# A change to a kernel

A Trainium2 kernel in raw Bass. Each change is traced through the code before it is run; then its result is given, and at the end why.

## The inputs

From the reference program:

~~~python
D_MODEL = 1024
BATCH = 1
SEQ = 1024
DEPTH = 1
DEC_BATCH = 8
DEC_SEQ = 8
PAST_LEN = 512
PAGE_SIZE = 128
D_MIX = D_MODEL
D_SSM = D_MIX // 2
D_ATTN = D_MIX - D_SSM
SSM_GROUP = 16
N_SSM_GROUPS = D_SSM // SSM_GROUP
SSM_STATE = 64
DT_MIN = 1e-3
DT_MAX = 1e-1
HEAD_DIM = 64
N_HEADS = D_ATTN // HEAD_DIM
D_IN = D_SSM + 3 * D_ATTN + N_HEADS
Q_BLOCK = 128
N_EXPERTS = 64
TOP_K = 6
N_EXPERT_GROUPS = 8
TOPK_GROUPS = 4
D_EXPERT = 256
D_SHARED = 256
ROUTED_SCALE = 2.5
MOE_BLOCK = 128
EPS = 1e-6
kernel_name = 'hymba_s5_fox_moe_adaln_step'
~~~

The reference program's inputs, by name, type and shape:

~~~text
x_prompt: float32 [1, 1024, 1024]
x_sample: float32 [8, 8, 1024]
c_prompt: float32 [1, 1024]
c_sample: float32 [8, 1024]
cache_k: float32 [1, 40, 128, 8, 64]
cache_v: float32 [1, 40, 128, 8, 64]
cache_logf: float32 [1, 40, 128, 8]
state_ssm_re: float32 [1, 8, 32, 64]
state_ssm_im: float32 [1, 8, 32, 64]
page_table: int32 [8, 4]
w_ada: float32 [1, 1024, 6144]
b_ada: float32 [1, 6144]
g_norm1: float32 [1, 1024]
w_in: float32 [1, 1024, 2056]
b_fgate: float32 [1, 8]
ssm_lambda_re: float32 [1, 32, 64]
ssm_lambda_im: float32 [1, 32, 64]
ssm_log_step: float32 [1, 32]
ssm_b_re: float32 [1, 32, 64, 16]
ssm_b_im: float32 [1, 32, 64, 16]
ssm_c_re: float32 [1, 32, 16, 64]
ssm_c_im: float32 [1, 32, 16, 64]
ssm_d: float32 [1, 32, 16]
w_glu: float32 [1, 512, 512]
b_glu: float32 [1, 512]
g_ssm_out: float32 [1, 512]
g_attn_out: float32 [1, 512]
w_out: float32 [1, 1024, 1024]
g_norm2: float32 [1, 1024]
w_router: float32 [1, 1024, 64]
router_bias: float32 [1, 64]
w_exp_gate: float32 [1, 64, 1024, 256]
w_exp_up: float32 [1, 64, 1024, 256]
w_exp_down: float32 [1, 64, 256, 1024]
w_sh_gate: float32 [1, 1024, 256]
w_sh_up: float32 [1, 1024, 256]
w_sh_down: float32 [1, 256, 1024]
g_final: float32 [1024]
w_ada_final: float32 [1024, 2048]
b_ada_final: float32 [2048]
~~~

## The kernel

This version passes the check below. Parts that the changes do not touch are left out, as marked.

~~~python
from contextlib import ExitStack
import numpy as np
import concourse.bass as bass
from concourse import mybir
ALU = mybir.AluOpType
ACT = mybir.ActivationFunctionType
F32 = mybir.dt.float32
BF16 = mybir.dt.bfloat16
I32 = mybir.dt.int32
AX = mybir.AxisListType
P = 128
D = 1024
KD = D // P
SEQ = 1024
CH = 8
NC_ = SEQ // CH
NSEQ = 8
NS = NSEQ * CH
T = SEQ + NS
NT = 9
H = 8
DH = 64
DA = H * DH
KA = DA // P
G = 32
GP = G // 2
GI = 16
NST = 64
PAGES = 4
PAGE = 128
PAST = PAGES * PAGE
E = 64
TOPK = 6
TOPG = 4
FE = 256
SCALE_ROUTED = 2.5
EPS = 1e-6
NM = 9
NADG = 4
KPER = 2
NPIECE = 4
NEG = -1e30
MAGIC = 12582912.0
MAXPAIR = (T * TOPK // P + E + 1) // 2
GU_RING = 6
DOWN_RING = 5
MAXBLK = 128
LANE = 32
CAPS = (10, 9, 9, 8, 8, 7) + (6,) * 5 + (5,) * 11 + (4,) * 8 + (3,) * 16 + (2,) * 14 + (1,) * 4
TWO_PI = 2.0 * np.pi
C1 = 6.28125
C2 = TWO_PI - C1
PI_SAFE = 3.1415925
IN_COLS = DA + 3 * DA + H
def rows(t):
    return P if t < 8 else NS
def sorted_rounds():
    left = {m: [r for r in range(E) if CAPS[r] % 4 == m] for m in range(4)}
    items = [[r] for r in left[0]]
    while left[1] and left[3]:
        items.append([left[3].pop(0), left[1].pop()] if CAPS[left[3][0]] > 4 else [left[1].pop(0), left[3].pop()])
    for m in (1, 2):
        while len(left[m]) > 1:
            items.append([left[m].pop(0), left[m].pop()])
    assert not (left[1] + left[2] + left[3]) and sum(CAPS) % 4 == 0
    length = lambda it: -(-sum(CAPS[r] for r in it) // 4)
    last = [it for it in items if len(it) < length(it) and len(it) == 1]
    rest = [it for it in items if it not in last]
    spread = []
    for sign, shift in ((1, 0.2), (-1, 0.7), (0, 0.5)):
        same = [it for it in rest if (length(it) > len(it)) - (length(it) < len(it)) == sign]
        spread += [((i + shift) / len(same), it) for i, it in enumerate(same)]
    order, rounds = [], []
    for it in [it for _, it in sorted(spread)] + last:
        a, cap_a = len(order), CAPS[it[0]]
        order += it
        rounds += [[(0, 4, a, 4 * i)] for i in range(cap_a // 4)]
        if len(it) == 2:
            n, m = cap_a % 4, CAPS[it[1]] % 4
            low, high = (n, a, cap_a - n), (m, a + 1, 0)
            if n < m:
                low, high = high, low
            rounds.append([(0, low[0], *low[1:]), (low[0], n + m, *high[1:])])
            rounds += [[(0, 4, a + 1, m + 4 * i)] for i in range(CAPS[it[1]] // 4)]
    return order, rounds
ORDER, ROUNDS = sorted_rounds()
NR = len(ROUNDS)
LAST_ROUND = [max(b for b, gs in enumerate(ROUNDS) if any(g[2] == k for g in gs)) for k in range(E)]
assert NR % 2 == 0
def col_tiles(b):
    gs = ROUNDS[b]
    if len(gs) == 1 or gs[0][1] == 2 and gs[1][1] == 4:
        return [g[:3] for g in gs]
    return [(lane, lane + 1, g[2]) for g in gs for lane in range(g[0], g[1])]
class Slots:
    def __init__(self, filled, drained):
        self.filled, self.drained = filled, drained
        self.count = [0] * len(filled)
        self.use = {}
    def fill(self, pe, key, s):
        if self.count[s]:
            pe.wait_ge(self.drained[s], self.count[s])
        self.count[s] += 1
        self.use[key] = (s, self.count[s])
    def full(self, ins, key):
        ins.then_inc(self.filled[self.use[key][0]], 1)
    def wait_full(self, eng, key):
        s, n = self.use[key]
        eng.wait_ge(self.filled[s], n)
    def empty(self, ins, key):
        ins.then_inc(self.drained[self.use[key][0]], 1)
    def wait_empty(self, eng, key):
        s, n = self.use[key]
        eng.wait_ge(self.drained[s], n)
def hymba_program(nc, ap, out):
    ctx = ExitStack()
    with ctx:
        def sem(name):
            return ctx.enter_context(nc.semaphore(name))
        arena_t = ctx.enter_context(nc.sbuf_tensor("arena", [P, 48928], F32))
        tail_t = ctx.enter_context(nc.sbuf_tensor("tail", [P, 4280], F32))
        psum = ctx.enter_context(nc.psum_tensor("psum", [P, 8, 512], F32))
        h2_dram = nc.dram_tensor("h2_rows", (T, D), F32, kind="Internal").ap()
        x1_dram = nc.dram_tensor("x1_tiles", (P, NT * D), F32, kind="Internal").ap()
        y_dram = nc.dram_tensor("moe_rows", (2 * (T + P), D), F32, kind="Internal").ap()
        def arena(at, *shape, dt=F32, parts=P):
            n = int(np.prod(shape))
            v = arena_t[0:parts, at:at + (n if dt != BF16 else (n + 1) // 2)]
            if dt != F32:
                v = v.bitcast(dt)
            names = "abcd"[:len(shape)]
            if len(shape) > 1:
                v = v.rearrange(f"p ({' '.join(names)}) -> p {' '.join(names)}", **dict(zip(names[1:], shape[1:])))
            return v
        tail_at = [0]
        def small(*shape, dt=F32, parts=P):
            n = int(np.prod(shape))
            n4 = n if dt != BF16 else (n + 1) // 2
            at = tail_at[0]
            tail_at[0] += n4
            assert tail_at[0] <= 4280, tail_at
            v = tail_t[0:parts, at:at + n4]
            if dt != F32:
                v = v.bitcast(dt)
            names = "abcd"[:len(shape)]
            if len(shape) > 1:
                v = v.rearrange(f"p ({' '.join(names)}) -> p {' '.join(names)}", **dict(zip(names[1:], shape[1:])))
            return v
        slot = [psum[:, 0:2, :].rearrange("p a b -> p (a b)"), psum[:, 2:4, :].rearrange("p a b -> p (a b)")] + [psum[:, b, :] for b in range(4, 8)]
        slots = Slots([sem(f"slot_filled{i}") for i in range(6)], [sem(f"slot_drained{i}") for i in range(6)])
        ident = small(P)
        iota_row = small(P)
        iota_part = small(1)
        ones_col = small(1)
        pack_t = small(100)
        mod_t = small(64, NM)
        a1 = small(KD, NM)
        a2 = small(KD, NM)
        af = small(KD, NM)
        tri = small(P, dt=BF16)
        ones_b = small(P, dt=BF16)
        rstd = small(NT)
        ssq = small(NT)
        x_buf = small(2, D)
        x_buf_at = tail_at[0] - 2 * D
        hT = arena(0, KD, T)
        ada_w = arena(8704, 2, KPER, 4 * 512)
        U = arena(8704, G, NC_ + NSEQ)
        Hp = arena(13056, 2, GP, NC_ + 1)
        w_u = arena(17184, KD, 512)
        S = arena(17184, 2, GP, NC_ + NSEQ)
# ... lines 172 to 179 left out
        BP = arena(25632, 2, GP, 8, GI)
        u8 = arena(25632, G, CH, GI, parts=NSEQ)
        CP = arena(29728, 2, GP, 9, GI)
        BS = arena(34336, GP, 2, 2, NST)
        M = arena(38432, G, P)
# ... lines 185 to 228 left out
        v_new = arena(45600, 2, DA, parts=CH)
        head_mask = arena(47712, DA, parts=NS)
        o_masked = arena(48224, DA, parts=NS)
        lf_pages = x_buf.rearrange("p a b -> p (a b)")[:, 0:256].rearrange("p (j n) -> p j n", j=PAGES)
        lf_s = x_buf.rearrange("p a b -> p (a b)")[0:NS, 256:776]
        c_s = x_buf.rearrange("p a b -> p (a b)")[0:NS, 776:1296]
        sel_seq = x_buf.rearrange("p a b -> p (a b)")[0:NS, 1296:1808].rearrange("p (b n) -> p b n", b=NSEQ)
        sel_row = x_buf.rearrange("p a b -> p (a b)")[0:NS, 1808:1928]
        new_mask = x_buf.rearrange("p a b -> p (a b)")[0:NS, 1928:1936]
        same_tok = x_buf.rearrange("p a b -> p (a b)")[0:NS, 1936:1944]
        s_one = x_buf.rearrange("p a b -> p (a b)")[0:NS, 1944:1952]
        causal = small(P)
        att_one = small(16)
        w_out = arena(21536, KD, D)
        oT = arena(0, KA, T)
        h2T = arena(4352, KD, T)
        x1 = arena(39200, NT, D)
        gate_rows = arena(29728, 2, D)
        h2_tok = arena(31776, 2, D)
        w_router = arena(33824, KD, E)
        a8 = small(2, GP)
        b_fg = small(1, parts=H)
        rstd_y = small(NT)
        pages_t = small(NSEQ * PAGES, parts=1).bitcast(I32)
        y = arena(21536, CH, G, GI)
        y8 = arena(25632, CH, G, GI, parts=NSEQ)
        sq_junk = arena(13056, D)
        fin_out = arena(47648, 2, 2 * P)
        sig = arena(45600, 2, 512)
        lf_b = x_buf.rearrange("p a b -> p (a b)")[0:H, 0:T]
        lf_c = arena(39200, T, parts=H)
        lf_tok = arena(40288, NT * H)
        c_tok = arena(40432, CH * H)
        sq_o = arena(8704, DA)
        sq_x1 = arena(4352, D)
        gate_s = arena(9216, KD, NS)
        fin_s_cols = arena(19456, 3, KD, NS)
        h2_row = arena(0, 2, D)
        sh_gu = arena(13056, KD, 2 * FE)
        sh_d = arena(17152, 2, D)
        gu_ring = arena(4096, GU_RING, 2, KD * FE)
        down_ring = [arena(28672, 2 * D)] + [arena(39200 + 2 * D * i, 2 * D) for i in range(DOWN_RING - 1)]
        x_rows = arena(0, 2, D)
        xTs = arena(2048, 2, KD, P)
        y_buf = arena(31776, 2, D)
        sh_g = arena(33824, 2, FE)
        sh_u = [arena(19200, FE), arena(4096, FE)]
        e_g = sh_g
        h_row = arena(48416, 2, FE)
        scores = arena(34336, NT, E)
        biased = arena(34912, NT, E)
        masked = arena(35488, NT, E)
        sel_f = arena(36064, NT, E)
        rank = arena(36640, NT, E)
        sort8 = arena(37216, NT, 8, 8)
        sel_b = arena(37792, NT, E, dt=BF16)
        g_score = arena(38080, NT, 8)
        g_left = arena(38152, NT, 8)
        top8 = arena(38224, NT, 8)
        cnt = arena(38296, E)
        nblk = arena(38360, E)
        ends = arena(38424, E)
        below = arena(38488, E)
        r_bias = arena(38552, E)
        blk_expert = arena(38616, 1)
        blk_base = arena(38617, 1)
        blk_tmp = arena(38618, 1)
        pad_row = arena(38619, 1)
        denom = arena(38620, NT)
        n_pairs_t = arena(38629, 1, parts=1).bitcast(I32)
        slot_cols = arena(38716, 2, 5)
        slot_v = arena(38636, 3)
        g_idx = arena(38644, 2).bitcast(I32)
        s_idx = arena(38646, 2).bitcast(I32)
        blk_rank = arena(38832, 2, 2, NT)
        tok_cols = arena(38736, 2, NT, 10, dt=BF16)
        onehot = arena(34336, 2, NT, P, dt=BF16)
        xb = x_buf.rearrange("p a b -> p (a b)")
        tok_all = xb[:, 0:1440].bitcast(BF16).rearrange("p (t e c) -> p t e c", t=NT, e=E)
        base_t = xb[:, 1440:1568]
        expert_i = xb[0:1, 1568:1696].bitcast(I32)
        sorted_i = arena(35488, E, parts=1).bitcast(I32)
        cap_row = arena(35552, E)
# ... lines 312 to 330 left out
        CHUNKS = [(0, 512), (512, 1024), (1024, T)]
        ATT = [(i, h) for h in range(H) for i in range(8)]
        N_PACK = 45
        N_PHYS = ap["cache_k"].shape[1]
        GLU_TILES = (range(0, 8), range(8, 9), range(0))
        CB_AT = 3
        def pt_keys(it):
            return range(0, ATT[it][0] + 1, 4)
        def groups_of(q):
            return range(8 * (q // 2) + q % 2, 8 * (q // 2 + 1), 2)
        def y_tile(t):
            return y[:, t].rearrange("p g i -> p (g i)")
        def square_y(act, i):
            n, m = divmod(i, KA)
            c0, c1 = CHUNKS[n]
            act.wait_ge(ys_ready, i + 1)
            if n and m == 0:
                slots.wait_full(act, ("SS", n - 1))
            act.activation(sq[:, m, 0:c1 - c0], ysT[:, m, c0:c1], ACT.Square).then_inc(sq_ready, 1)
# ... lines 350 to 402 left out
        (ones_set, fg_exp, ss_root, smp_pool, gate_ready, rows_stored, o_done, o_sq, x1_ready, x1_sq, xn2_ready, rstd2_ready, h2_ready, scores_ready,
         sh_gu_out, sh_h, ys2_ready, routed, blocks_ready, table_ready, shared_stored, ld_rb, ld_shared, idx_mm, turned, gu_done,
         ht_turned, down_done, onehot_ready, idx_read, xt_copied, h_done, ht_copied, y_act, y_dve, scatter_done, idx_done, g_done,
         rank_step, slot_step, row_step, pool_tick, scattered, routed_done, rows_ready, x2_ready, x2_sq, y_out_ready, pad_scores, cols_ready) = (sem(n) for n in (
# ... lines 407 to 409 left out
            "rank_step slot_step row_step pool_tick scattered routed_done rows_ready x2_ready x2_sq y_out_ready pad_scores cols_ready").split())
        ld_gu = [sem(f"ld_gu{i}") for i in range(GU_RING)]
        ld_down = [sem(f"ld_down{i}") for i in range(DOWN_RING)]
        gathered, stored_h2, stored_ys = ([sem(f"{n}{i}") for i in range(2)] for n in "gathered stored_h2 stored_ys".split())
        ld_y = [sem(f"ld_y{t}") for t in range(NT)]
        steps = {"dve": 0, "act": 0, "pool": 0}
        def dlink(ins):
            steps["dve"] += 1
            ins.then_inc(dve_step, 1)
            nc.vector.wait_ge(dve_step, steps["dve"])
        def alink(ins):
            steps["act"] += 1
            ins.then_inc(act_step, 1)
            nc.scalar.wait_ge(act_step, steps["act"])
        def plink(ins):
            steps["pool"] += 1
            ins.then_inc(pool_step, 1)
            nc.gpsimd.wait_ge(pool_step, steps["pool"])
        def store(eng, dst, src, s=None, n=16):
            if s is None:
                n_stored[0] += 16
                eng.dma_start(dst, src).then_inc(stored, 16)
            else:
                eng.dma_start(dst, src).then_inc(s, 16)
        hT_tile = hT[:, :, 0:SEQ].rearrange("p k (c t) -> p t k c", t=CH)
        def tile_of(buf, t, k=None):
            if t == 8:
                return buf[:, :, SEQ:T] if k is None else buf[:, k, SEQ:T]
            v_ = buf[:, :, 0:SEQ].rearrange("p k (c t) -> p t k c", t=CH)[:, t]
            return v_ if k is None else v_[:, k]
        block = ctx.enter_context(nc.Block())
        @block.tensor
        def _(pe):
# ... lines 443 to 463 left out
            def turn_mod(g):
                slots.wait_empty(pe, ("ADA", g))
                fill(pe, ("ADT", g), 4 + g % 2)
                for i in range(4):
                    ins = pe.transpose(slot[4 + g % 2][:, i * P:(i + 1) * P], mod_row[:, g % 2, i * P:(i + 1) * P], ident)
                full(ins, ("ADT", g))
# ... lines 470 to 501 left out
            def project_u(t):
                slots.wait_empty(pe, ("X", t))
                if t == 0:
                    pe.wait_ge(ld["wu"], 16)
                fill(pe, ("U", t), 2 + t % 2)
                for k in range(KD):
                    ins = pe.matmul(slot[2 + t % 2][0:rows(t), :], tile_of(hT, t, k), w_u[:, k, :], start=(k == 0), stop=(k == KD - 1))
                full(ins, ("U", t))
# ... lines 510 to 561 left out
            def turn_y(t):
                if t == 8:
                    pe.wait_ge(moved, 32 * CH)
                fill(pe, ("YT", t), 2 + t % 2)
                for k in range(KA):
                    src = y_s[:, k * P:(k + 1) * P] if t == 8 else y_tile(t)[:, k * P:(k + 1) * P]
                    ins = pe.transpose(slot[2 + t % 2][:, k * P:k * P + rows(t)], src, ident[0:rows(t), 0:rows(t)])
                full(ins, ("YT", t))
# ... lines 570 to 572 left out
            def sum_squares(n):
                c0, c1 = CHUNKS[n]
                pe.wait_ge(sq_ready, 4 * (n + 1))
                fill(pe, ("SS", n), 5)
                for t in range(c0 // P, (c1 + P - 1) // P):
                    for k in range(KA):
                        ins = pe.matmul(slot[5][0:rows(t), t:t + 1], sq[:, k, t * P - c0:t * P - c0 + rows(t)], ones_col, start=(k == 0), stop=(k == KA - 1))
                full(ins, ("SS", n))
# ... lines 581 to 624 left out
            def spread_sums(h, s_):
                fill(pe, ("CB", h), s_)
                for n in range(2):
                    ins = pe.matmul(slot[s_][:, n * 512:(n + 1) * 512], ident[0:H, h:h + 1].to_broadcast([H, P]), c_row[:, n * 512:(n + 1) * 512], start=True, stop=True)
                full(ins, ("CB", h))
            spread_sums(0, 0)
            slots.wait_empty(pe, ("V", 7))
            def logits(it):
                i, h = ATT[it]
                fill(pe, ("L", it), it % 2)
                for c0 in range(0, (i + 1) * P, 512):
                    c1 = min(c0 + 512, (i + 1) * P)
                    ins = pe.matmul(slot[it % 2][:, c0:c1], qT[:, h, i * P:(i + 1) * P], kT[:, h // 2, c0:c1], start=True, stop=True)
                full(ins, ("L", it))
            def weigh(it):
                i, h = ATT[it]
                fill(pe, ("O", it), 4 + it % 2)
                for j in range(i + 1):
                    if j % 4 == 0:
                        slots.wait_empty(pe, ("PT", it, j))
                    ins = pe.matmul(slot[4 + it % 2][:, 0:DH], pt[:, it % 2, j * P:(j + 1) * P], v[:, j, h * DH:(h + 1) * DH], start=(j == 0), stop=(j == i))
                full(ins, ("O", it))
# ... lines 647 to 668 left out
            def turn_keys(b):
                pe.wait_ge(ld_page[b % 2], 16 * PAGES * (b // 2 + 1))
                for j in range(KA):
                    s_, at = ((1, 0), (1, PAST), (2, 0), (3, 0))[j]
                    if j != 1:
                        fill(pe, ("SK", b, j), s_)
                    for m in range(PAGES):
                        ins = pe.transpose(slot[s_][:, at + m * PAGE:at + (m + 1) * PAGE], kpg[:, b % 2, m, j * P:(j + 1) * P], ident)
                    if j:
                        full(ins, ("SK", b, 0 if j == 1 else j))
            def add_rows(b):
                slots.wait_empty(pe, ("SO", b))
                if b == 0:
                    fill(pe, "SR", 5)
                ins = pe.matmul(slot[5][0:NS, :], sel_row[:, 56 - CH * b:56 - CH * b + NS], o_masked[:, :], start=(b == 0), stop=(b == NSEQ - 1))
                if b < NSEQ - 1:
                    ins.then_inc(smp_om, 1)
                else:
                    full(ins, "SR")
# ... lines 688 to 732 left out
            def project_out(t, half):
                fill(pe, ("W", t, half), half)
                for n in range(2):
                    for k in range(KA):
                        lhs = tile_of(oT, t, k) if half else ysT[:, k, t * P:t * P + rows(t)]
                        ins = pe.matmul(slot[half][0:rows(t), n * 512:(n + 1) * 512], lhs, w_out[:, half * KA + k, n * 512:(n + 1) * 512], start=(k == 0), stop=(k == KA - 1))
                full(ins, ("W", t, half))
# ... lines 740 to 753 left out
            def second_norm(t):
                slots.wait_empty(pe, ("X2", t))
                fill(pe, ("H2", t), 1)
                for k in range(KD):
                    ins = pe.transpose(slot[1][0:rows(t), k * P:(k + 1) * P], h2T[:, k, t * P:t * P + rows(t)], ident)
                full(ins, ("H2", t))
                fill(pe, ("R", t), 4)
                for k in range(KD):
                    ins = pe.matmul(slot[4][0:rows(t), 0:E], h2T[:, k, t * P:t * P + rows(t)], w_router[:, k, :], start=(k == 0), stop=(k == KD - 1))
                full(ins, ("R", t))
            def shared_gate_up(t):
                fill(pe, ("GS", t), 2 + t % 2)
                for k in range(KD):
                    ins = pe.matmul(slot[2 + t % 2][0:rows(t), :], h2T[:, k, t * P:t * P + rows(t)], sh_gu[:, k, :], start=(k == 0), stop=(k == KD - 1))
                full(ins, ("GS", t))
# ... lines 769 to 781 left out
            def shared_down(t):
                pe.wait_ge(sh_h, t + 1)
                fill(pe, ("HS", t), 4)
                for k in range(2):
                    ins = pe.transpose(slot[4][:, k * P:k * P + rows(t)], h_row[0:rows(t), t % 2, k * P:(k + 1) * P], ident[0:rows(t), 0:rows(t)])
                full(ins, ("HS", t))
                slots.wait_empty(pe, ("HS", t))
                fill(pe, ("YS2", t), t % 2)
                for n in range(2):
                    for k in range(2):
                        ins = pe.matmul(slot[t % 2][0:rows(t), n * 512:(n + 1) * 512], hTs[:, k, 0:rows(t)], sh_d[:, k, n * 512:(n + 1) * 512], start=(k == 0), stop=(k == 1))
                full(ins, ("YS2", t))
            for s_ in (idx_mm, turned, gu_done, ht_turned, down_done):
                pe.sem_inc(s_, 2)
            def index(b, par):
                pe.wait_ge(onehot_ready, b + 1)
                pe.wait_ge(idx_read, b + 1)
                n = 10 if isinstance(b, int) and b < NR and len(ROUNDS[b]) == 2 else 5
                for i in range(NT):
                    ins = pe.matmul(slot[5][:, 0:n], onehot[:, par, i, :], tok_cols[:, par, i, 0:n], start=(i == 0), stop=(i == NT - 1))
                ins.then_inc(idx_mm, 1)
# ... lines 803 to 839 left out
            def turn(b, par, gathers):
                pe.wait_ge(gathered[par], gathers * 16)
                pe.wait_ge(xt_copied, b + 1)
                for k in range(KD):
                    ins = pe.transpose(slot[0][:, k * P:(k + 1) * P], x_rows[:, par, k * P:(k + 1) * P], ident)
                ins.then_inc(turned, 1)
            def weights_of(b, par, pair, loaded, n):
                depth = len(loaded)
                if isinstance(b, int) and b < NR:
                    for k in sorted({g[2] for g in ROUNDS[b]}):
                        pe.wait_ge(loaded[k % depth], n * (k // depth + 1))
                    return [(lo * LANE, hi * LANE, k % depth) for lo, hi, k in col_tiles(b)]
                at = (E + par) % depth
                pe.wait_ge(loaded[at], pair * n + n * (len(range(at, E, depth)) + 1))
                return [(0, P, at)]
            def gate_up(b, par, pair=0):
                pe.wait_ge(xt_copied, b + 2)
                pe.wait_ge(h_done, b + 1)
                tiles = weights_of(b, par, pair, ld_gu, 32)
                for k in range(KD):
                    for lo, hi, at in tiles:
                        gu = gu_ring[:, GU_RING - 1 - at, :, k * FE:(k + 1) * FE]
                        ins = pe.matmul(slot[2 + par][lo:hi, :].rearrange("p (u n) -> p u n", u=2), xTs[:, par, k, lo:hi], gu, start=(k == 0), stop=(k == KD - 1))
                ins.then_inc(gu_done, 1)
            def down(b, par, pair=0):
                pe.wait_ge(ht_copied, b + 2)
                pe.wait_ge(y_act, b + 1)
                pe.wait_ge(y_dve, b + 1)
                tiles = weights_of(b, par, pair, ld_down, 16)
                for n in range(2):
                    for k in range(2):
                        for lo, hi, at in tiles:
                            ins = pe.matmul(slot[1][lo:hi, n * 512:(n + 1) * 512], hTs[:, k, lo:hi], down_ring[at][:, k * D + n * 512:k * D + (n + 1) * 512], start=(k == 0), stop=(k == 1))
                ins.then_inc(down_done, 1)
            def turn_h(b, par):
                pe.wait_ge(h_done, b + 3)
                pe.wait_ge(ht_copied, b + 1)
                for k in range(2):
                    ins = pe.transpose(slot[4][:, k * P:(k + 1) * P], h_row[:, par, k * P:(k + 1) * P], ident)
                ins.then_inc(ht_turned, 1)
            def round_(b, par, gathers, pair=0, next_pair=0):
                gate_up(b + 1, 1 - par, next_pair)
                turn(b + 2, par, gathers)
                down(b, par, pair)
                turn_h(b + 1, 1 - par)
                index(b + 4, par)
# ... lines 886 to 909 left out
        def _(dve):
            full, empty = slots.wait_full, slots.empty
            tt, ts, stt, cp = dve.tensor_tensor, dve.tensor_scalar, dve.scalar_tensor_tensor, dve.tensor_copy
            def cmul(dr, di, ar, ai, br, bi, t, sign=1):
                dlink(tt(t, ai, bi, ALU.mult))
                dlink(tt(dr, ar, br, ALU.mult))
                dlink(tt(dr, dr, t, ALU.subtract))
                dlink(tt(t, ar, bi, ALU.mult))
                dlink(tt(di, ai, br, ALU.mult))
                if sign > 0:
                    dlink(tt(di, di, t, ALU.add))
                else:
                    dlink(stt(di, di, -1.0, t, ALU.mult, ALU.subtract))
# ... lines 923 to 989 left out
            def over_i(a, n=GI):
                return a.unsqueeze(2).to_broadcast([P, GP, n])
# ... lines 992 to 1114 left out
            def y_out(t):
                m = rows(t)
                full(dve, ("YT", t))
                empty(cp(yT[:, :, t * P:t * P + m], slot[2 + t % 2].rearrange("p (k c) -> p k c", k=KA)[:, :, 0:m]), ("YT", t))
# ... lines 1119 to 1170 left out
            def one_over_sum(it):
                dve.wait_ge(p_ready, it + 1)
                if it >= 4:
                    slots.wait_empty(dve, ("O", it - 4))
                dve.reciprocal(att_one[:, 4 + it % 4:5 + it % 4], att_one[:, 12 + it % 4:13 + it % 4]).then_inc(recip_ready, 1)
# ... lines 1176 to 1208 left out
            def keys_out(b):
                for j in (2, 3):
                    full(dve, ("SK", b, j))
                    empty(cp(k_ts[:, b % 2, j, :], slot[j]), ("SK", b, j))
# ... lines 1213 to 1254 left out
            for t in range(NT):
# ... lines 1256 to 1262 left out
                dlink(tt(mix, mix, gate_rows[0:m, int(t == 8), :], ALU.mult))
                tt(x1[0:m, t, :], x1[0:m, t, :], mix, ALU.add).then_inc(x1_ready, 1)
            dve.wait_ge(x1_sq, NT)
            dlink(ts(ssq, ssq, 1.0 / D, EPS, ALU.mult, ALU.add))
# ... lines 1267 to 1347 left out
            dlink(ts(release_f, iota_row[0:1, 0:2 * MAXPAIR], float(NR + 1), None, ALU.add))
            for row, depth in ((release_gu, GU_RING), (release_down, DOWN_RING)):
                for q in range(2):
                    ins = dve.memset(release_f[:, q:q + 1], float(LAST_ROUND[E - depth + q] + 3))
# ... lines 1352 to 1388 left out
            def rlink(ins, s_, val):
                ins.then_inc(s_, 1)
                dve.wait_ge(s_, val)
# ... lines 1392 to 1427 left out
            def hidden(b, par):
                dve.wait_ge(g_done, b + 1)
                dve.wait_ge(ht_turned, b + 1)
                by_f = lambda a: a.rearrange("r (p k) -> r p k", k=2)
                tt(h_row[:, par, :].rearrange("r (k p) -> r p k", k=2), by_f(e_g[:, par, :]), by_f(slot[2 + par][:, FE:2 * FE]), ALU.mult).then_inc(h_done, 1)
            def hidden_out(b):
                dve.wait_ge(ht_turned, b + 3)
                dve.wait_ge(down_done, b + 2)
                cp(hTs.rearrange("p k c -> p (k c)"), slot[4][:, 0:2 * P]).then_inc(ht_copied, 1)
            rank_rows(0, 0)
            rank_rows(1, 1)
            slot_index(0, 0)
            slot_index(1, 1)
            rank_rows(2, 0)
            slot_index(2, 0)
            rank_rows(3, 1)
            hidden(0, 0)
            hidden_out(0)
            slot_index(3, 1)
            rank_rows(4, 0)
            dve.wait_ge(shared_stored, 1)
            def round_(b, par, ahead=None):
                at = slice(b, b + 1) if isinstance(b, int) else bass.ds(b, 1)
                mixed = ROUNDS[b][0][1] % 4 if isinstance(b, int) and b < NR else 0
                hidden(b + 1, 1 - par)
                rank_rows(b + 5, 1 - par, ahead)
                dve.wait_ge(scatter_done, b + 1)
                rlink(ts(s_idx[:, par:par + 1], row_all[:, at], row_off[:, mixed:mixed + 1], None, ALU.add), row_step, b + 1)
                dve.wait_ge(down_done, b + 3)
                ts(y_buf[:, par, 512:D], slot[1][:, 512:D], w_all[:, at], None, ALU.mult).then_inc(y_dve, 1)
                hidden_out(b + 1)
                dve.wait_ge(y_act, b + 2)
                slot_index(b + 4, par)
            for b in range(NR):
                round_(b, b % 2, b + 5 - NR if b + 5 >= NR else None)
            with dve.Fori(0, n_pairs) as j:
                for par in range(2):
                    round_(j * 2 + (NR + par), par, j * 2 + (par + 5))
            dve.wait_ge(down_done, n_pairs * 2 + (NR + 2))
            for q, src in enumerate((mod_t[:, 40:48, 1:NM], af[:, :, 1:NM], mod_t[:, 48:56, 1:NM])):
                dlink(cp(fin_s_cols[:, q].rearrange("p k (b s) -> p k b s", b=NSEQ), src.unsqueeze(3).to_broadcast([P, KD, NSEQ, CH])))
            dve.sem_inc(cols_ready, 1)
            dve.wait_ge(rows_ready, 1)
            for t in range(NT + 2):
                if t < NT:
                    m, s_ = rows(t), int(t == 8)
                    dve.wait_ge(ld_y[t], 48)
                    dlink(tt(y_rows[0:m, t, :], y_rows[0:m, t, :], y_rows2[t][0:m, :], ALU.add))
                    dlink(tt(y_rows[0:m, t, :], y_rows[0:m, t, :], fin_rows[0:m, s_, :], ALU.mult))
                    tt(x1[0:m, t, :], x1[0:m, t, :], y_rows[0:m, t, :], ALU.add).then_inc(x2_ready, 1)
                if 1 <= t <= NT:
                    m = rows(t - 1)
                    dve.wait_ge(x2_sq, t)
                    ts(ssq[0:m, t - 1:t], ssq[0:m, t - 1:t], 1.0 / D, EPS, ALU.mult, ALU.add).then_inc(x_var, 1)
                if t >= 2:
                    i = t - 2
                    m, s_ = rows(i), int(i == 8)
                    dve.wait_ge(x_std, NT + 3 + i)
                    dlink(dve.reciprocal(rstd[0:m, i:i + 1], rstd[0:m, i:i + 1]))
                    dlink(stt(x1[0:m, i, :], x1[0:m, i, :], rstd[0:m, i:i + 1], fin_rows[0:m, 2 + s_, :], ALU.mult, ALU.mult))
                    tt(x1[0:m, i, :], x1[0:m, i, :], fin_rows[0:m, 4 + s_, :], ALU.add).then_inc(y_out_ready, 1)
        @block.scalar
        def _(act):
            full, empty = slots.wait_full, slots.empty
            f = act.activation
            act.wait_ge(ld["cond"], 32)
            alink(f(cond_act, cond, ACT.Silu))
            act.sem_inc(cs_ready, 1)
            sv = [s5_small[:, i, :] for i in range(24)]
            r, r2, sn, cs = sv[6:10]
            act.wait_ge(s5_angles, 1)
            alink(f(sn, r, ACT.Sin))
            f(cs, r2, ACT.Sin).then_inc(s5_trig, 1)
            def mod_out(g):
                full(act, ("ADT", g))
                for j in range(4):
                    for i in range(4):
                        c = 16 * g + 4 * j + i
                        last = i == 3 and j == 3
                        ins = f(mod_t[:, c, :], slot[4 + g % 2][:, i * P + 32 * j:i * P + 32 * j + NM], ACT.Identity, bias=pack_t[:, c:c + 1])
                        ins.then_inc(slots.drained[4 + g % 2] if last else act_step, 1)
                        if not last:
                            steps["act"] += 1
                act.wait_ge(slots.drained[4 + g % 2], slots.use[("ADT", g)][1])
                act.sem_inc(mod_done, 1)
            for g in range(NADG):
                full(act, ("ADA", g))
                if g >= 2:
# ... lines 1516 to 1523 left out
            def u_out(t):
                full(act, ("U", t))
                src = slot[2 + t % 2]
                if t < 8:
                    if t == 0:
                        act.wait_ge(toeplitz, 16 * CH)
                    empty(f(u[:, :, t, :], src.rearrange("p (g i) -> p g i", g=G), ACT.Copy), ("U", t))
                else:
                    empty(f(u_s, src[0:NS, :], ACT.Copy), ("U", t))
# ... lines 1533 to 1587 left out
            def spread_out(h):
                full(act, ("CB", h))
                if h >= 2:
                    act.wait_ge(s_ready, 8 * (h - 1))
                empty(f(neg_c[h % 2], slot[slots.use[("CB", h)][0]], ACT.Copy, scale=-1.0), ("CB", h))
            def exponentials(it):
                n = (ATT[it][0] + 1) * P
                act.wait_ge(s_ready, it + 1)
                if it >= 2:
                    full(act, ("PT", it - 2, pt_keys(it - 2)[-1]))
                if it >= 4:
                    act.wait_ge(recip_ready, it - 3)
                f(pr[:, it % 2, 0:n], sc[:, it % 2, 0:n], ACT.Exp, bias=att_one[:, it % 2:it % 2 + 1],
                  accum_out=att_one[:, 12 + it % 4:13 + it % 4]).then_inc(p_ready, 1)
            def attention_out(it):
                i, h = ATT[it]
                full(act, ("O", it))
                act.wait_ge(recip_ready, it + 1)
                empty(f(o_tok[:, i, h * DH:(h + 1) * DH], slot[4 + it % 2][:, 0:DH], ACT.Copy, scale=att_one[:, 4 + it % 4:5 + it % 4]), ("O", it))
# ... lines 1607 to 1620 left out
            def keys_out(b):
                full(act, ("SK", b, 0))
                if b == 0:
                    full(act, ("O", len(ATT) - 1))
                if b >= 2:
                    full(act, ("SL", b - 2))
                empty(f(k_ts[:, b % 2, 0:2, :].rearrange("p k n -> p (k n)"), slot[1], ACT.Copy), ("SK", b, 0))
# ... lines 1628 to 1663 left out
            for t in range(NT):
# ... lines 1665 to 1667 left out
                m = rows(t)
                f(sq_x1[0:m, :], x1[0:m, t, :], ACT.Square, accum_out=ssq[0:m, t:t + 1]).then_inc(x1_sq, 1)
            act.wait_ge(x_var, NT + 2)
            f(rstd, ssq, ACT.Sqrt).then_inc(x_std, 1)
            act.wait_ge(rstd2_ready, 1)
            act.wait_ge(x1_sq, NT)
            def rows_out(t):
                m = rows(t)
                full(act, ("H2", t))
                if t >= 2:
                    act.wait_ge(stored_h2[t % 2], 16 * (t // 2))
                f(h2_row[0:m, t % 2, :].rearrange("r (k p) -> r p k", k=KD), slot[1][0:m, :].rearrange("r (p k) -> r p k", k=KD), ACT.Copy).then_inc(h2_ready, 1)
                act.wait_ge(h2_ready, t + 1)
                act.sem_inc(slots.drained[1], 1)
                full(act, ("R", t))
                empty(f(scores[0:m, t, :], slot[4][0:m, 0:E], ACT.Sigmoid), ("R", t))
            for t in range(NT):
                m = rows(t)
                if t >= 2:
                    full(act, ("X2", t - 2))
                f(h2_tok[0:m, t % 2, :], x1[0:m, t, :], ACT.Copy, scale=rstd[0:m, t:t + 1]).then_inc(xn2_ready, 1)
                if t:
                    rows_out(t - 1)
# ... lines 1691 to 1718 left out
            def rows_turned(b, par):
                act.wait_ge(turned, b + 3)
                act.wait_ge(gu_done, b + 1)
                f(xTs[:, par].rearrange("p k c -> p (k c)"), slot[0], ACT.Copy).then_inc(xt_copied, 1)
            def gate(b, par):
                act.wait_ge(gu_done, b + 3)
                act.wait_ge(h_done, b + 1)
                f(e_g[:, par, :], slot[2 + par][:, 0:FE], ACT.Silu).then_inc(g_done, 1)
# ... lines 1727 to 1730 left out
            def round_(b, par):
                at = slice(b, b + 1) if isinstance(b, int) else bass.ds(b, 1)
                gate(b + 1, 1 - par)
                rows_turned(b + 2, par)
                act.wait_ge(down_done, b + 3)
                act.wait_ge(scatter_done, b + 1)
                act.wait_ge(idx_done, b + 1)
                f(y_buf[:, par, 0:512], slot[1][:, 0:512], ACT.Copy, scale=w_all[:, at]).then_inc(y_act, 1)
# ... lines 1739 to 1751 left out
            for t in range(NT + 1):
                if t < NT:
                    m = rows(t)
                    act.wait_ge(x2_ready, t + 1)
                    if t:
                        act.wait_ge(x2_sq, t)
                    f(sq_junk2[0:m, :], x1[0:m, t, :], ACT.Square, accum_out=ssq[0:m, t:t + 1]).then_inc(x2_sq, 1)
                if t:
                    m = rows(t - 1)
# ... lines 1761 to 1817 left out
            def gather(b, par):
                pool.wait_ge(idx_done, b + 1)
                pool.wait_ge(turned, b + 1)
                pool.sem_inc(pool_tick, 1)
                pool.indirect_dma_start(x_rows[:, par, :], None, h2_dram, bass.IndirectOffsetOnAxis(ap=g_idx[:, par:par + 1], axis=0)).then_inc(gathered[par], 16)
# ... lines 1823 to 1827 left out
            def round_(b, par):
                pool.wait_ge(y_act, b + 2)
                pool.wait_ge(y_dve, b + 2)
                pool.sem_inc(pool_tick, 1)
                pool.indirect_dma_start(y_dram, bass.IndirectOffsetOnAxis(ap=s_idx[:, par:par + 1], axis=0), y_buf[:, par, :], None,
                                        compute_op=ALU.add).then_inc(scattered, 16)
                gather(b + 4, par)
                pool.wait_ge(scattered, (b + 1) * 16)
                pool.sem_inc(scatter_done, 1)
# ... lines 1837 to 1843 left out
        def _(sp):
# ... lines 1845 to 1848 left out
            def load_ada(n):
                g, q = divmod(n, NPIECE)
                if n >= 2:
                    g2, q2 = divmod(n - 2, NPIECE)
                    if q2 == NPIECE - 1:
                        slots.wait_full(sp, ("ADA", g2))
                    else:
                        sp.wait_ge(ada_used, g2 * (NPIECE - 1) + q2 + 1)
                src = ap["w_ada"][0][:, g * 2048:(g + 1) * 2048] if g < 3 else ap["w_ada_final"]
                dma(ada_w[:, n % 2], src.rearrange("(k p) n -> p k n", p=P)[:, q * KPER:(q + 1) * KPER, :]).then_inc(ld_ada[n % 2], 16)
# ... lines 1859 to 1934 left out
            def load_pages(b, dst, src, done):
                for j in range(PAGES):
                    i = b * PAGES + j
                    pg = sp.value_load(pages_t[0:1, i:i + 1], min_val=0, max_val=N_PHYS - 1)
                    dma(dst[:, b % 2, j, :], ap[src][0, bass.ds(pg, 1)].rearrange("a p h d -> (a p) (h d)")).then_inc(done[b % 2], 16)
            for b in range(NSEQ):
                if b >= 2:
                    slots.wait_full(sp, ("SK", b - 2, 3))
                load_pages(b, kpg, "cache_k", ld_page)
                if b >= 2:
                    slots.wait_full(sp, ("SO", b - 2))
                if b == 0:
                    sp.wait_ge(stored_k[0], 16 * 5)
                    sp.wait_ge(stored_k[1], 16 * 4)
                dma(v_new[:, b % 2, :], v[b * CH:(b + 1) * CH, 8, :]).then_inc(ld_vnew[b % 2], 16)
                load_pages(b, vpg, "cache_v", ld_vpage)
                if 3 <= b < 7:
                    if b == 3:
                        sp.wait_ge(smp_q, 1)
                    k0 = 2 * (b - 3)
                    dma(w_out[:, k0:k0 + 2, :], ap["w_out"][0].rearrange("(k p) n -> p k n", p=P)[:, k0:k0 + 2, :]).then_inc(ld["wout"], 16)
            slots.wait_full(sp, ("SL", 7))
            slots.wait_full(sp, ("SO", 7))
            sp.wait_ge(stored, n_stored[0])
            dma(w_router, ap["w_router"][0].rearrange("(k p) n -> p k n", p=P)).then_inc(ld["router"], 16)
            slots.wait_full(sp, "SR")
            dma(x1[:, 0:8, :], ap["x_prompt"][0].rearrange("(c t) d -> c t d", t=CH)).then_inc(ld_res, 16)
            dma(x1[0:NS, 8, :], ap["x_sample"].rearrange("b s d -> (b s) d")).then_inc(ld_res, 16)
            slots.wait_full(sp, ("OT", 8))
            slots.wait_full(sp, ("OT", 7))
            dma(sh_gu[:, :, 0:FE], ap["w_sh_gate"][0].rearrange("(k p) n -> p k n", p=P)).then_inc(ld_shared, 16)
            dma(sh_gu[:, :, FE:], ap["w_sh_up"][0].rearrange("(k p) n -> p k n", p=P)).then_inc(ld_shared, 16)
            dma(sh_d, ap["w_sh_down"][0].rearrange("(k p) n -> p k n", p=P)).then_inc(ld_shared, 16)
            slots.wait_full(sp, ("W", NT - 1, 1))
            dma(r_bias, ap["router_bias"].to_broadcast([P, E])).then_inc(ld_rb, 16)
            for t in range(NT):
                sp.wait_ge(h2_ready, t + 1)
                store(sp, h2_dram[t * P:t * P + rows(t), :], h2_row[0:rows(t), t % 2, :], stored_h2[t % 2])
            sp.wait_ge(stored_h2[0], 80)
            sp.wait_ge(stored_h2[1], 64)
            sp.sem_inc(rows_stored, 1)
            dma(x1_dram[:, 0:8 * D], x1[:, 0:8, :].rearrange("p t d -> p (t d)")).then_inc(stored_h2[0], 16)
            dma(x1_dram[0:NS, 8 * D:], x1[0:NS, 8, :]).then_inc(stored_h2[0], 16)
            sp.wait_ge(routed, 1)
            dma(y_dram[T:, :].rearrange("(a p) d -> p a d", p=E), y_zero[0:E, :].unsqueeze(1).to_broadcast([E, (T + 2 * P) // E, D])).then_inc(stored_h2[1], 16)
            for t in range(NT - 1):
                sp.wait_ge(ys2_ready, t + 1)
                store(sp, y_dram[t * P:t * P + rows(t), :], y_buf[0:rows(t), t % 2, :], stored_ys[t % 2])
            eg = ap["w_exp_gate"][0].rearrange("e (p k) n -> e p (k n)", p=P)
            eu = ap["w_exp_up"][0].rearrange("e (p k) n -> e p (k n)", p=P)
            ed = ap["w_exp_down"][0].rearrange("e (p k) n -> e p (k n)", p=P)
            def load_gu(e, q):
                for i, w_e in enumerate((eg, eu)):
                    dma(gu_ring[:, GU_RING - 1 - q, i, :], w_e[bass.ds(e, 1)].rearrange("a p n -> (a p) n")).then_inc(ld_gu[q], 16)
            def load_down(e, q):
                dma(down_ring[q], ed[bass.ds(e, 1)].rearrange("a p n -> (a p) n")).then_inc(ld_down[q], 16)
            def gu_sorted(k):
                e = sp.value_load(sorted_i[0:1, ORDER[k]:ORDER[k] + 1], min_val=0, max_val=E - 1)
                if k >= GU_RING:
                    sp.wait_ge(gu_done, 3 + LAST_ROUND[k - GU_RING])
                load_gu(e, k % GU_RING)
                return e
            def down_sorted(k, e):
                if k >= DOWN_RING:
                    sp.wait_ge(down_done, 3 + LAST_ROUND[k - DOWN_RING])
                load_down(e, k % DOWN_RING)
            sp.wait_ge(table_ready, 1)
            slots.wait_full(sp, ("W", NT - 1, 1))
            e_before = gu_sorted(0)
            e_now = gu_sorted(1)
            down_sorted(0, e_before)
            t = NT - 1
            sp.wait_ge(ys2_ready, NT)
            store(sp, y_dram[t * P:t * P + rows(t), :], y_buf[0:rows(t), t % 2, :], stored_ys[t % 2])
            sp.wait_ge(xn2_ready, NT)
            sp.wait_ge(stored_h2[0], 112)
            for k in range(2, GU_RING):
                e_before, e_now = e_now, gu_sorted(k)
                down_sorted(k - 1, e_before)
            sp.wait_ge(stored_ys[0], 80)
            sp.wait_ge(stored_ys[1], 64)
            sp.wait_ge(stored_h2[1], 80)
            sp.sem_inc(shared_stored, 1)
            for k in range(GU_RING, E):
                e_before, e_now = e_now, gu_sorted(k)
                down_sorted(k - 1, e_before)
            down_sorted(E - 1, e_now)
            sp.wait_ge(table_ready, 4)
            n_pairs = sp.value_load(n_pairs_t[0:1, 0:1], min_val=1, max_val=MAXPAIR)
            with sp.Fori(0, n_pairs) as j:
                for q in range(2):
                    e = sp.value_load(expert_i[0:1, bass.ds(j * 2 + q, 1)], min_val=0, max_val=E - 1)
                    release = sp.value_load(release_gu[0:1, bass.ds(j * 2 + q, 1)], min_val=3, max_val=NR + MAXBLK)
                    sp.wait_ge(gu_done, release)
                    load_gu(e, (E + q) % GU_RING)
                    release = sp.value_load(release_down[0:1, bass.ds(j * 2 + q, 1)], min_val=3, max_val=NR + MAXBLK)
                    sp.wait_ge(down_done, release)
                    load_down(e, (E + q) % DOWN_RING)
            sp.wait_ge(down_done, n_pairs * 2 + (NR + 1))
            sp.sem_inc(ld_gu[E % GU_RING], 32)
            sp.wait_ge(routed_done, 1)
            for t in range(NT):
                dma(y_rows[0:rows(t), t, :], y_dram[t * P:t * P + rows(t), :]).then_inc(ld_y[t], 16)
                dma(x1[0:rows(t), t, :], x1_dram[0:rows(t), t * D:(t + 1) * D]).then_inc(ld_y[t], 16)
                dma(y_rows2[t][0:rows(t), :], y_dram[T + P + t * P:T + P + t * P + rows(t), :]).then_inc(ld_y[t], 16)
            for t in range(NT):
                sp.wait_ge(y_out_ready, t + 1)
                dst = out["y_prompt"][0].rearrange("(c t) d -> t c d", t=CH)[t] if t < 8 else out["y_sample"].rearrange("b s d -> (b s) d")
                store(sp, dst, x1[0:rows(t), t, :])
            sp.wait_ge(stored, n_stored[0])
            sp.wait_ge(stored_k[0], 80)
            sp.wait_ge(stored_k[1], 64)
_INS = ['x_prompt', 'x_sample', 'c_prompt', 'c_sample', 'cache_k', 'cache_v', 'cache_logf', 'state_ssm_re', 'state_ssm_im', 'page_table',
        'w_ada', 'b_ada', 'g_norm1', 'w_in', 'b_fgate', 'ssm_lambda_re', 'ssm_lambda_im', 'ssm_log_step', 'ssm_b_re', 'ssm_b_im',
        'ssm_c_re', 'ssm_c_im', 'ssm_d', 'w_glu', 'b_glu', 'g_ssm_out', 'g_attn_out', 'w_out', 'g_norm2', 'w_router', 'router_bias',
        'w_exp_gate', 'w_exp_up', 'w_exp_down', 'w_sh_gate', 'w_sh_up', 'w_sh_down', 'g_final', 'w_ada_final', 'b_ada_final']
_OUTS = [('y_prompt', (1, SEQ, D)), ('y_sample', (NSEQ, CH, D)),
         ('k_prompt', (1, 1, SEQ, H, DH)), ('v_prompt', (1, 1, SEQ, H, DH)), ('logf_prompt', (1, 1, SEQ, H)),
         ('ssm_re_prompt', (1, 1, G, NST)), ('ssm_im_prompt', (1, 1, G, NST)),
         ('k_sample', (1, NSEQ, CH, H, DH)), ('v_sample', (1, NSEQ, CH, H, DH)), ('logf_sample', (1, NSEQ, CH, H)),
         ('ssm_re_sample', (1, NSEQ, G, NST)), ('ssm_im_sample', (1, NSEQ, G, NST))]
def kernel(**inputs):
    import numpy as _np
    import concourse.bacc as _bacc
    from concourse import mybir as _mybir
    from concourse.bass_utils import run_bass_kernel_spmd as _run
    nc = _bacc.Bacc("TRN2", target_bir_lowering=False, num_devices=1)
    arrays, ap, out = {}, {}, {}
    for name in _INS:
        a = _np.ascontiguousarray(inputs[name])
        arrays[f"in_{name}"] = a
        ap[name] = nc.dram_tensor(f"in_{name}", a.shape, _mybir.dt.from_np(a.dtype), kind="ExternalInput").ap()
    for name, shape in _OUTS:
        out[name] = nc.dram_tensor(f"out_{name}", shape, _mybir.dt.float32, kind="ExternalOutput").ap()
    hymba_program(nc, ap, out)
    r = _run(nc, [arrays], core_ids=[0])
    return tuple(r.results[0][f"out_{name}"] for name, _ in _OUTS)
~~~

## The check

Each version is built for the chip and then run in the instruction-level simulator with its race detector on. The run must end, and the outputs must be finite and agree with the reference within bounds. A version can fail by a data race, a semaphore race, a deadlock, NaN or inf, wrong values, a read of memory that it has not written, or a refusal by the build. The simulator fills memory that was never written with NaN and refuses most reads of bytes that still belong to an earlier tile.

## Change 1, to the kernel above

~~~diff
--- before.py
+++ after.py
@@ -42,8 +42,8 @@
 NEG = -1e30
 MAGIC = 12582912.0
 MAXPAIR = (T * TOPK // P + E + 1) // 2
-GU_RING = 6
-DOWN_RING = 5
+GU_RING = 5
+DOWN_RING = 3
 MAXBLK = 128
 LANE = 32
 CAPS = (10, 9, 9, 8, 8, 7) + (6,) * 5 + (5,) * 11 + (4,) * 8 + (3,) * 16 + (2,) * 14 + (1,) * 4
@@ -121,7 +121,6 @@
         tail_t = ctx.enter_context(nc.sbuf_tensor("tail", [P, 4280], F32))
         psum = ctx.enter_context(nc.psum_tensor("psum", [P, 8, 512], F32))
         h2_dram = nc.dram_tensor("h2_rows", (T, D), F32, kind="Internal").ap()
-        x1_dram = nc.dram_tensor("x1_tiles", (P, NT * D), F32, kind="Internal").ap()
         y_dram = nc.dram_tensor("moe_rows", (2 * (T + P), D), F32, kind="Internal").ap()
         def arena(at, *shape, dt=F32, parts=P):
             n = int(np.prod(shape))
@@ -267,7 +266,7 @@
         sh_gu = arena(13056, KD, 2 * FE)
         sh_d = arena(17152, 2, D)
         gu_ring = arena(4096, GU_RING, 2, KD * FE)
-        down_ring = [arena(28672, 2 * D)] + [arena(39200 + 2 * D * i, 2 * D) for i in range(DOWN_RING - 1)]
+        down_ring = [arena(4096 + 2 * D * (11 + i), 2 * D) for i in (1, 0)] + [arena(4096 + 2 * D * 10, 2 * D)]
         x_rows = arena(0, 2, D)
         xTs = arena(2048, 2, KD, P)
         y_buf = arena(31776, 2, D)
@@ -1471,7 +1470,7 @@
             for t in range(NT + 2):
                 if t < NT:
                     m, s_ = rows(t), int(t == 8)
-                    dve.wait_ge(ld_y[t], 48)
+                    dve.wait_ge(ld_y[t], 32)
                     dlink(tt(y_rows[0:m, t, :], y_rows[0:m, t, :], y_rows2[t][0:m, :], ALU.add))
                     dlink(tt(y_rows[0:m, t, :], y_rows[0:m, t, :], fin_rows[0:m, s_, :], ALU.mult))
                     tt(x1[0:m, t, :], x1[0:m, t, :], y_rows[0:m, t, :], ALU.add).then_inc(x2_ready, 1)
@@ -1973,8 +1972,6 @@
             sp.wait_ge(stored_h2[0], 80)
             sp.wait_ge(stored_h2[1], 64)
             sp.sem_inc(rows_stored, 1)
-            dma(x1_dram[:, 0:8 * D], x1[:, 0:8, :].rearrange("p t d -> p (t d)")).then_inc(stored_h2[0], 16)
-            dma(x1_dram[0:NS, 8 * D:], x1[0:NS, 8, :]).then_inc(stored_h2[0], 16)
             sp.wait_ge(routed, 1)
             dma(y_dram[T:, :].rearrange("(a p) d -> p a d", p=E), y_zero[0:E, :].unsqueeze(1).to_broadcast([E, (T + 2 * P) // E, D])).then_inc(stored_h2[1], 16)
             for t in range(NT - 1):
@@ -2000,17 +1997,16 @@
                 load_down(e, k % DOWN_RING)
             sp.wait_ge(table_ready, 1)
             slots.wait_full(sp, ("W", NT - 1, 1))
-            e_before = gu_sorted(0)
-            e_now = gu_sorted(1)
-            down_sorted(0, e_before)
+            e_now = gu_sorted(0)
+            down_sorted(0, e_now)
             t = NT - 1
             sp.wait_ge(ys2_ready, NT)
             store(sp, y_dram[t * P:t * P + rows(t), :], y_buf[0:rows(t), t % 2, :], stored_ys[t % 2])
             sp.wait_ge(xn2_ready, NT)
-            sp.wait_ge(stored_h2[0], 112)
-            for k in range(2, GU_RING):
+            for k in range(1, GU_RING):
                 e_before, e_now = e_now, gu_sorted(k)
-                down_sorted(k - 1, e_before)
+                if k > 1:
+                    down_sorted(k - 1, e_before)
             sp.wait_ge(stored_ys[0], 80)
             sp.wait_ge(stored_ys[1], 64)
             sp.wait_ge(stored_h2[1], 80)
@@ -2035,7 +2031,6 @@
             sp.wait_ge(routed_done, 1)
             for t in range(NT):
                 dma(y_rows[0:rows(t), t, :], y_dram[t * P:t * P + rows(t), :]).then_inc(ld_y[t], 16)
-                dma(x1[0:rows(t), t, :], x1_dram[0:rows(t), t * D:(t + 1) * D]).then_inc(ld_y[t], 16)
                 dma(y_rows2[t][0:rows(t), :], y_dram[T + P + t * P:T + P + t * P + rows(t), :]).then_inc(ld_y[t], 16)
             for t in range(NT):
                 sp.wait_ge(y_out_ready, t + 1)
~~~

### Trace

1. The diff, hunk by hunk.
- Constants: `GU_RING` 6→5, `DOWN_RING` 5→3. This touches `ld_gu`, `ld_down`, slot arithmetic and release tables.
- `x1_dram` is removed.
- `down_ring` now has three addresses, all below 39200.
- VectorE's `ld_y[t]` wait goes 48→32.
- The two spill DMAs of `x1` go, with 32 counts of `stored_h2[0]`.
- SP prologue: only expert 0 is loaded early; the `stored_h2[0]` wait of 112 goes; the loop runs `range(1, GU_RING)`, with `down_sorted` from k=2.
- The reload of `x1` goes.

2. Addresses, in fp32 words. One gate/up slot is 2·8·256 = 4096, so `gu_ring` spans 4096 to 24576. Slot q sits at index 4−q: q0 20480–24576, q1 16384–20480, q4 4096–8192. `down_ring` is [28672–30720, 26624–28672, 24576–26624]. The pieces abut without overlap and stay below `y_buf` at 31776. Down slot 0 keeps its address. `x1` is 39200 + 9·1024 = 48416, where `h_row` starts, so `x1` no longer meets a ring.

3. Is anything still live under the first loads? Slot q0 and all three down slots cover 20480–30720, where `w_out` (21536–29728) was. `slots.wait_full(sp, ("W", NT - 1, 1))` puts PE's last read of it first. Down slot 0 also covers part of `gate_rows`; its address and its `table_ready` wait are unchanged. VectorE's mixing multiply is closed by `dlink`, and the next add feeds `x1_ready`, upstream of the scores that the table needs. Slots q1 to q4 cover 4096–20480: `sh_gu`, `sh_d`, `h2T` and both `sh_u`. Their loads follow `sp.wait_ge(ys2_ready, NT)`, which comes after the last shared down product. That closes the overlap.

4. Prologue trips. `e_now` = e0, then `down_sorted(0, e0)`. k=1: `e_before`=e0, load gu 1, no down. k=2: gu 2, down 1 with e1. k=3: gu 3, down 2. k=4: gu 4, down 3 with e3. The main loop's k=5 loads gu 5 and down 4. The last down is 63. Each expert appears once and e matches its k.

5. Down 3 now has 3 >= `DOWN_RING`, so `sp.wait_ge(down_done, 3 + LAST_ROUND[0])` runs before `sp.sem_inc(shared_stored, 1)`. VectorE sits at `dve.wait_ge(shared_stored, 1)` before its rounds. Is this a cycle? It depends on `LAST_ROUND[0]`. In `sorted_rounds`, the sign 0 group has eight cap-4 singles, the pair of caps 7 and 1, and eleven 5+3 pairs: 20 items, first key 0.5/20 = 0.025. Sign 1 has five items, first key 0.2/5 = 0.04. Sign −1 has ten, first key 0.07. The first item is therefore rank 22 alone, cap 4, one round. `LAST_ROUND[0]` = 0 and the wait is for 3: the credit of 2 plus `down(0)`.

6. Can `down(0)` finish without VectorE's rounds? PE's `round_(0)` first runs `gate_up(1)`: `xt_copied` 3, `h_done` 2, and expert k=1 (second item is the 9+3 pair, k=1 in rounds 1 and 2), already loaded. `turn(2)` needs gather 2, whose `slot_index(2, 0)` VectorE issues before the `shared_stored` wait. `down(0)` needs `ht_copied` 2, supplied by `hidden_out(0)`, also before that wait. It needs `y_act` 1 and `y_dve` 1: the round-0 increments themselves wait `down_done` 3, so working code must credit these beforehand. `down(1)` would need `y_dve` 2, from VectorE's round 0, and would have locked; it is not required here. The ScalarE and GpSimd lines just before their rounds are left out; a `shared_stored` wait ahead of their prologue work cannot be excluded, but nothing printed shows one.

7. Main ring deadlock. `gu_sorted(k)` waits for the gate of the last round of k−5, with gates through k−1 and downs through k−2 issued. `down_sorted(k-1)` waits for the down of the last round of k−4. PE issues `gate_up(L+1)` before `down(L)`, and L+1 needs at most expert k−1 (a mixed round ends at k−3, and a next mixed round pairs k−2 with k−1); gates reach k. `down(L)` needs at most k−3; downs reach k−2. The last two items are the cap-8 singles, k=62 and 63, so `down_sorted(63)` waits on k=60 with every gate loaded. No cycle.

8. Tail counts. Gate slots for the dynamic pair are 64%5=4 and 65%5=0. Slot 4 got 12 static loads and slot 0 got 13; `len(range(at, E, depth))` gives 12 and 13. Down slots are 1 and 2, 21 loads each, matching. Release entries use `E - depth + q`: gate 59, 60 in slots 4, 0; down 61, 62 in slots 1, 2. Both agree. For j=1, q=0 the release is NR+3, exactly the end of round NR that used that slot. The trailing `gate_up` waits slot 4, and `ld_gu[E % GU_RING]` is still index 4. It reads 4096–8192, filled already, and precedes the last `down` in PE order, so `fin_s_cols` at 19456–20992 is written after ring reads there.

9. Does a slot's semaphore mix two loads? `ld_gu[q]` gains 32 per refill. A refill is issued only after `gu_done` of its last reader, which itself waited for the full earlier count. The Trainium skill's page on DMA warns that only the full count proves landing when transfers share a semaphore; each wait covers every transfer issued on that slot.

10. `stored_h2` now: index 0 gets 5·16 = 80, waited before `rows_stored`; index 1 gets 64 + 16 = 80, matching the later wait of 80. The printed code has no remaining wait for 112. `ld_y[t]` receives two DMAs, 32, matching.

11. Who supplies `x1` to the final add? VectorE's own mixing add, kept in SBUF. ScalarE's reads for `h2_tok` precede scoring and the table. The removed spill read needed no other guard. Printed overlays of 39200–48416 (`M`, `lf_c`, `sig`, `head_mask`) serve earlier phases. `y_rows`, `y_rows2` and `fin_rows` have unseen addresses, but were already live beside the reloaded `x1`. A left-out routed-phase buffer could only have used tile 8's 47392–48416, since the old ring held the rest; nothing printed places one there.

12. No fault follows from printed lines. The riskiest new access is the load of down 3 before `shared_stored`, closed by `LAST_ROUND[0]` being 0 and `hidden_out(0)` preceding VectorE's wait. If unseen prologue lines contradict this, a deadlock would come first. The forecast is a pass.

Verdict before the run: it passes the check (chance of passing: 83 in 100).

### Result

The version passed the check. It also gave the right result on a Trainium2 chip.

## Why change 1 passed

A near version failed with a data race:

~~~text
RaceCondition: Single-core race (core 0)
READ(arena) without proper synchronization with prior op WRITE(arena) that updates ld_gu1 to 16, but this READ only waited on ld_gu1 >= 0. The prior op is SDMA packets on HWDGE queue of SP (qSPDynamicHW) engines 0,1,2,3,4,5,6,7,8,9,10,11,12,13,14,15 (#271 on engine 0).
Prior Instruction I-19604 :  SP DMACopy out=[dt.float32@arena_set+16384:[[48928, 128], [1, 2048]], R64[SP_bcreg0_lo:SP_bcreg0_hi]] in=[dt.float32@in_w_exp_gate_set:R[SP_tmp_19602][[2048, 128], [1, 2048]], R64[SP_bcreg0_lo:SP_bcreg0_hi]] queue=qSPDynamicHW mode=Copy oob_is_err=True cce_op=AluOpType.bypass single_packet=False ant_dge_precooked=True  update:S[ld_gu1]+=16
[cut]
~~~

From that version to this one:

~~~diff
--- before.py
+++ after.py
@@ -1998,14 +1998,14 @@
             sp.wait_ge(table_ready, 1)
             slots.wait_full(sp, ("W", NT - 1, 1))
-            e_before = gu_sorted(0)
-            e_now = gu_sorted(1)
-            down_sorted(0, e_before)
+            e_now = gu_sorted(0)
+            down_sorted(0, e_now)
             t = NT - 1
             sp.wait_ge(ys2_ready, NT)
             store(sp, y_dram[t * P:t * P + rows(t), :], y_buf[0:rows(t), t % 2, :], stored_ys[t % 2])
             sp.wait_ge(xn2_ready, NT)
-            for k in range(2, GU_RING):
+            for k in range(1, GU_RING):
                 e_before, e_now = e_now, gu_sorted(k)
-                down_sorted(k - 1, e_before)
+                if k > 1:
+                    down_sorted(k - 1, e_before)
             sp.wait_ge(stored_ys[0], 80)
             sp.wait_ge(stored_ys[1], 64)
~~~

Shrinking the ring moves the slots, because gate/up slot q starts at `4096 + 4096 * (GU_RING - 1 - q)`. With six slots, slots 0 and 1 held 24576–28672 and 20480–24576, so both could load once `slots.wait_full(sp, ("W", NT - 1, 1))` had freed `w_out`. With five, slot 0 is 20480–24576 but slot 1 is 16384–20480, over the end of `sh_gu` (13056–17152) and all of `sh_d` (17152–19200). The shared expert still reads those.

The near version still ran `gu_sorted(1)` early. Its message names a write from `in_w_exp_gate` at `arena_set+16384`, 2048 words, updating `ld_gu1` to 16, against a read that waited only for 0. The reader is cut off; a shared-expert matmul on `sh_gu` or `sh_d` is likely.

The passing version loads only expert 0 early. Slots 1 to 4 follow `sp.wait_ge(ys2_ready, NT)`, after the last shared down product. The rule comes from the code's addresses and the message.

Down load 3 already stood before `shared_stored`, but with `DOWN_RING` 3 it now has to wait there for a slot. Its wait is `3 + LAST_ROUND[0]`, and the first item is a lone cap-4 expert, so `LAST_ROUND[0]` is 0 and only `down(0)` is needed. VectorE's `hidden_out(0)` stands before its `shared_stored` wait. The left-out prologues are covered only by the passing run.

The trace in hindsight. The forecast was right. Step 3 decided it: it put slots 1 to 4 over `sh_gu`, `sh_d`, `h2T` and `sh_u`, and closed them with `ys2_ready`; the near version's race is that overlap. Step 5 miscounts the groups: it leaves the five 6+2 pairs out of sign 0, and the groups really have 25, 3 and 7 items for signs 0, 1 and −1, with first keys 0.02, 0.067 and 0.1. Rank 22 alone still comes first, so `LAST_ROUND[0]` is 0 as it says. Step 6's second item is therefore not the 9+3 pair but rank 23 alone, at key 1.5/25 = 0.06, so k=1 has round 1 only. Its conclusion stands, since `gate_up(1)` needs only k=1. Step 11's "nothing printed places one there" passed over `fin_out`, printed at 47648–48160 inside `x1` tile 8; when it is used is left out. The addresses, load counts and release indices of steps 2, 4, 7 and 8 recount correctly. Steps 6 and 11 rested on left-out ScalarE, GpSimd and buffer lines; the simulator run settles both doubts for the checker, and the chip run gave the right result.

To carry over. When a ring is made shorter and its slot addresses count down from its depth, recompute each slot's bytes and check every early load against the wait that frees the buffer now beneath it. Then check that a load moved past its ring depth before a release signal waits only for work that does not need that signal.
